# A change to a kernel

A Trainium2 kernel in raw Bass. Each change is traced through the code before it is run; then its result is given, and at the end why.

## The inputs

From the reference program:

~~~python
D_MODEL = 1024
BATCH = 1
SEQ = 512
DEPTH = 2
HEAD_DIM = 64
ROPE_THETA = 10000.0
EPS = 1e-6
N_MIXERS = 2
DIL_GROUPS = ((128, 1), (512, 4), (2048, 16))
N_DIL_GROUPS = len(DIL_GROUPS)
DIL_HEADS = D_MODEL // HEAD_DIM
DIL_WIDTH = DIL_HEADS * HEAD_DIM
DIL_IN = 3 * N_DIL_GROUPS * DIL_WIDTH + DIL_WIDTH
DIFF_HEADS = D_MODEL // HEAD_DIM // 2
DIFF_QK_DIM = HEAD_DIM
DIFF_V_DIM = 2 * HEAD_DIM
DIFF_WIDTH = DIFF_HEADS * DIFF_V_DIM
DIFF_QK_WIDTH = 2 * DIFF_HEADS * DIFF_QK_DIM
DIFF_IN = 2 * DIFF_QK_WIDTH + 2 * DIFF_WIDTH
Q_BLOCK = 128
N_DIL_LAYERS = (DEPTH + 1) // 2
N_DIFF_LAYERS = DEPTH // 2
MEM_LEN = 256
MIX_WIDTH = D_MODEL
ML_HEADS = 4
ML_WIDTH = MIX_WIDTH // 2
ML_HD = ML_WIDTH // ML_HEADS
ML_CHUNK = 64
RG_WIDTH = MIX_WIDTH - ML_WIDTH
RG_BLOCKS = 4
RG_BW = RG_WIDTH // RG_BLOCKS
RG_CONV = 4
RG_C = 8.0
IN_COLS = 4 * ML_WIDTH + 2 * ML_HEADS + 2 * RG_WIDTH
SW_HEADS = 16
SW_KV_HEADS = 4
SW_HD = D_MODEL // SW_HEADS
SW_WINDOW = 128
X_HEADS = 4
def setup_inputs(seed=0):
    out = dict(first_inputs(seed))
    for name, value in second_inputs(seed + 1).items():
        if name != "x":
            out[name + "_2"] = value
    return out
def setup_inputs(seed=0):
    import zlib
    import numpy as np
    out = dict(_drawn_inputs(seed))
    spreads = {}
    factors = {'diff_lambda_q2': 3.062,
     'diff_lambda_k2': 8.0,
     'ev_conv_b_2': 3.679,
     'ev_rg_ba_2': 8.0,
     'ev_rg_bx_2': 8.0,
     'od_sinks_2': 3.437,
     'g_mix_post_2': 4.487,
     'g_x_pre_2': 4.908,
     'g_x_post_2': 4.224,
     'g_mem_2': 3.17,
     'g_ff_pre_2': 4.633,
     'g_ff_post_2': 4.893}
    for name, (base, spread) in spreads.items():
        noise = np.random.default_rng([zlib.crc32(name.encode()), seed]).standard_normal(out[name].shape)
        drawn = base * np.exp(spread * noise) if base else spread * noise
        out[name] = __import__('jax').numpy.asarray(drawn.astype(out[name].dtype))
    for name, factor in factors.items():
        out[name] = (out[name] * factor).astype(out[name].dtype)
    return out
~~~

## The kernel

This version passes the check below. Parts that the changes do not touch are left out, as marked.

~~~python
import math
from contextlib import ExitStack
import numpy as np
import concourse.bass as bass
from concourse import mybir
F32 = mybir.dt.float32
F32R = mybir.dt.float32r
BF16 = mybir.dt.bfloat16
I32 = mybir.dt.int32
ALU = mybir.AluOpType
ACT = mybir.ActivationFunctionType
AX = mybir.AxisListType.X
S = 512
D = 1024
P = 128
KT = D // P
TT = S // P
# ... lines 18 to 42 left out
PHASE_TILES = [("dil", 80), ("dil_out", 8), ("diff", 32), ("diff_out", 8), ("ev", 25), ("ev_out", 8),
               ("x0", 24), ("x0_out", 8), ("ff0", 64), ("sw", 12), ("sw_out", 8),
# ... lines 45 to 62 left out
GAINS_POST = {"dil": 0, "diff": 1, "ev": 2, "sw": 3, "x0": 4, "x1": 5, "ff0": 6, "ff1": 7}
def build(nc, x, mem, positions, tiles, cols, post, consts, masks, maskd_in, rgw, out, upto="all"):
    ctx = ExitStack()
    with ctx:
        def sb(name, shape, dt=F32):
# ... lines 68 to 73 left out
        F = sb("F", [P, KT, S])
# ... lines 75 to 88 left out
        maskn = sb("maskn", [P, 768])
# ... lines 90 to 100 left out
        PS = ctx.enter_context(nc.psum_tensor("PS", [P, 8, 512], F32))
        SB0, SB1, TB0, TB1, OB, XB = 2, 3, 4, 5, 6, 7
        SV0 = 2
        Sps = PS[:, SB0:SB0 + 2, :].rearrange("p b n -> p (b n)")
        Tps = PS[:, TB0:TB0 + 2, :].rearrange("p b n -> p (b n)")
# ... lines 106 to 120 left out
        aux_taken = sem("aux_taken")
        scores_ready = sem("scores_ready")
        max_ready = sem("max_ready")
        exp_ready = sem("exp_ready")
        probs_ready = sem("probs_ready")
        pt_psum = sem("pt_psum")
        pt_ready = sem("pt_ready")
        pv_done = sem("pv_done")
        y_taken = sem("y_taken")
# ... lines 130 to 161 left out
        def wait(eng, s, value):
            if isinstance(value, int) and value <= 0:
                return
            eng.wait_ge(s, value)
        class Count:
            def __init__(self):
                self.n = {}
            def get(self, key):
                return self.n.get(key, 0)
            def add(self, key, k=1):
                self.n[key] = self.n.get(key, 0) + k
# ... lines 173 to 179 left out
        PLACES = (1, 0, 2, 3)
# ... lines 181 to 215 left out
        UNIT = {"dil": 0, "diff": 32, "ev": 64, "x0": 80, "sw": 96, "x1": 128}
        AUX = {"dil": 0, "diff": 72, "ev": 96, "sw": 100}
        READY = {"dil": 0, "diff": 24, "ev": 32, "sw": 36}
        LIN = {"dil": 0, "diff": 80, "ev": 112, "x0": 137, "sw": 153, "x1": 165}
        def wk(at, n=512):
            return work[:, at:at + n]
# ... lines 222 to 265 left out
        def xpt(k): return wk(12288 + 256 * (k % 2), 256)
        def sraw(a): return wk(512 * (a % 2))
        def svt(a): return wk(12288 + 512 * (a - 2))
        def skp(a): return wk(1024 + 1024 * a)
        def skm(a): return wk(1536 + 1024 * a)
        def sk(l, m): return (skp if l % 2 == m else skm)(l // 2)[64 * m:64 * m + 64, :]
# ... lines 272 to 278 stand in the diff
        YF = wk(8192, 4096).rearrange("p (t n) -> p t n", t=TT)
        def hidden(f): return F[:, 4 * (f % 2):4 * (f % 2) + 4, :]
        hid_hi7, hid_lo7 = F_parts[:, 0:4, :], F_parts[:, 4:8, :]
        def hs(a): return wk(7168 + 512 * (a % 2))
        def rows_hi(i): return forms[:, 2 * i, :].rearrange("p (k n) -> p k n", k=2)
        def rows_lo(i): return forms[:, 2 * i + 1, :].rearrange("p (k n) -> p k n", k=2)
# ... lines 285 to 322 left out
        def early(heads):
            first = [(0, t, k) for k in range(heads) for t in range(3)] + [(0, 3, k) for k in range(heads)]
            return first + [(0, t, k) for k in range(heads, 7) for t in range(TT)]
# ... lines 326 to 328 left out
        EV_EARLY += [(0, t, 7) for t in range(TT)]
        DIL_EARLY = early(7) + [(1, 0, 0), (1, 0, 1)] + [(0, t, 7) for t in range(TT)]
        DIFF_EARLY = [(0, t, k) for k in range(2) for t in range(2)] + [(0, 2, 0), (0, 2, 1)] + early(6)[6:15]
        DIFF_EARLY += [(0, 3, k) for k in range(4)] + [(0, t, 5) for t in range(3)] + [(0, 3, 4), (0, 3, 5)]
        DIFF_EARLY += [(1, 0, k) for k in range(4)] + [(0, t, 6) for t in range(TT)]
        DIFF_EARLY += [(1, 0, 4), (1, 0, 5)] + [(0, t, 7) for t in range(TT)]
# ... lines 335 to 340 stand in the diff
        REGION = (2, 6, 4, 2, 4, 6, 4)
        REGION_FREE = (-3, -1, 0, 1, 3, 2, 5)
        block = ctx.enter_context(nc.Block())
        @block.sync
        def _(sp):
            def load(n, s, again=True, at=None):
                at = n if at is None else at
                src = tiles[at] if isinstance(at, int) else tiles[bass.ds(at, 1)].rearrange("a p n -> (a p) n")
                for h in range(2):
# ... lines 350 to 352 left out
                    sp.dma_start(raw[:, s, hc], src[:, hc]).then_inc(loaded[s][h], 16)
            def ff_loads(l):
                b, at = BASE[f"ff{l}"], FIRST_LOAD[f"ff{l}"]
                for q, g in enumerate(FF_GROUPS):
                    for j in range(4):
                        dst = raws[PLACES[j]]
                        for h in range(2):
# ... lines 360 to 368 left out
                            sp.dma_start(dst[:, hc], tiles[at + 4 * q + j][:, hc])\
# ... lines 370 to 378 left out
            sp.dma_start(maskn[:, :], masks).then_inc(masks_in, 16)
# ... lines 380 to 382 left out
            def swap_halves(src, a, evac):
                sp.wait_ge(lin_evac, evac)
                for at in range(0, P, 32):
                    to = at ^ 32
                    sp.dma_start(swp(a)[to:to + 32, :], src[at:at + 32, :]).then_inc(halves_swapped[a % 2], 16)
# ... lines 388 to 411 left out
            b = BASE["sw"]
# ... lines 413 to 422 left out
            for m in range(12):
                if m >= 6:
                    swap_halves(sraw(m), m, LIN["sw"] + m + 1)
# ... lines 426 to 428 left out
                if m in (2, 3):
                    sp.wait_ge(aux_taken, AUX["sw"] + m - 1)
# ... lines 431 to 433 left out
                else:
                    swap_halves(sraw(m), m, LIN["sw"] + m + 1)
# ... lines 436 to 439 left out
        def _(pool):
            def rest(n, slot, src, weights=None):
                for h in range(2):
# ... lines 443 to 446 left out
                    nc.gpsimd.tensor_tensor(w_of(wl, slot)[:, hc], src[:, hc], w_of(wh, slot)[:, hc].bitcast(F32),
# ... lines 448 to 462 left out
            in_units = BASE["sw"] + 9
            rests(N_D, BASE["ff0"])
            ff_rests(0)
            rests(BASE["sw"], in_units)
            for t in range(7):
                n = in_units + t
                rest(n, slot_of(n), raws[load_of(n) % 2], weights=UNIT["sw"] + 4 * t + 4)
# ... lines 470 to 472 left out
        def _(pe):
# ... lines 474 to 480 left out
            def feature_tile(n, slot, bank, lin, width=S, first_u=None, taken=lin_evac, leaves=False, at=0):
                wait(pe, taken, lin - 1)
# ... lines 483 to 516 left out
            def first_tiles(n, u0, taken=y_copied, evacuated=None, banks=PLAIN):
                half_tiles(n, 0, u0, banks, [(0, 0, KT), (1, 0, KT), (2, 0, KT), (3, 0, 4)])
                pe.wait_ge(taken, c.get("out") if evacuated is None else evacuated)
# ... lines 520 to 522 left out
            def scores(U, parts, ahead=1):
                wait(pe, max_ready, U + 1 - ahead)
                for o, q, k, first, last in parts:
                    ins = nc.tensor.matmul(o, q, k, start=first, stop=last)
                ins.then_inc(scores_ready, 1)
            def transposes(U, ps, srcs, ahead=1):
                wait(pe, pt_ready, U + 1 - ahead)
                pe.wait_ge(probs_ready, U + 1)
                for n, a in enumerate(srcs):
                    last = nc.tensor.transpose(ps[:, n * P:(n + 1) * P], a, ident)
                last.then_inc(pt_psum, 1)
            def chain(out, pairs):
                for n, (a, b) in enumerate(pairs):
                    last = nc.tensor.matmul(out, a, b, start=n == 0, stop=n == len(pairs) - 1)
                return last
            def tok_block(n, slot0, K, banks, u0=None, free=None, rows=None, t0=0):
                xh, xl = rows or (uh, ul)
                for j in range(K // 2):
                    slot = (slot0 + j) % G_RING
                    for t, b in enumerate(banks):
                        if free is not None and j == 0:
                            wait(pe, y_evac, free(t))
# ... lines 545 to 589 left out
            def out_projection(name, begun=0, mem=False, free=None):
# ... lines 591 to 596 left out
                if free is not None:
                    pe.wait_ge(y_taken, free)
# ... lines 599 to 605 left out
                def turn_rows():
                    pe.wait_ge(y_copied, c.get("out") - 4)
# ... lines 608 to 611 left out
            def dil_scores(A, ap, n, banks=(SB0, SB1), ahead=1):
                lo, hi = max(n - 1, 0) * P, (n + 1) * P
                heads = [slice(0, 64), slice(64, 128)]
                parts = [(PS[:, banks[h], lo - (n - 1) * P:2 * P],
                          dq(ap, 0)[h64, n * P:hi], dk(ap, 0)[h64, lo:hi], True, True)
                         for h, h64 in enumerate(heads)]
                parts += [(PS[32 * r:32 * r + 32, banks[h], 128 + g * P:128 + g * P + hi // 4],
                           dq(ap, g)[h64, n * P + 32 * r:n * P + 32 * r + 32], dk(ap, g)[h64, r:hi:4], True, True)
                          for g in (1, 2) for r in range(4) for h, h64 in enumerate(heads)]
                scores(A * 4 + n, parts, ahead)
            def dil_transposes(A, n):
                wait(pe, pt_ready, A * 4 + n)
                pe.wait_ge(probs_ready, A * 4 + (n + 1))
                for b in range(4):
                    for h in range(2):
                        last = nc.tensor.transpose(PS[:, TB0 + h, b * P:(b + 1) * P], dsm(n)[:, h, b * P:(b + 1) * P],
                                                   ident)
                last.then_inc(pt_psum, 1)
            def dil_pv(A, ap):
                wait(pe, y_taken, A)
                pe.wait_ge(aux_taken, A * 9 + 9)
                pe.wait_ge(pt_ready, A * 4 + 4)
                heads = [slice(0, 64), slice(64, 128)]
                for n in range(TT):
                    for h, h64 in enumerate(heads):
                        last = nc.tensor.matmul(PS[h64, OB, n * P:(n + 1) * P], dv(ap, 0)[:, n, h64],
                                                dpt[:, n, h, P:2 * P], start=n == 0, stop=False)
                last.then_inc(pv_done, 1)
                for n in range(1, TT):
                    for h, h64 in enumerate(heads):
                        last = nc.tensor.matmul(PS[h64, OB, n * P:(n + 1) * P], dv(ap, 0)[:, n - 1, h64],
                                                dpt[:, n, h, 0:P], start=False, stop=False)
                last.then_inc(pv_done, 1)
                for g in (1, 2):
                    for r in range(4):
                        for h, h64 in enumerate(heads):
# ... lines 648 to 651 left out
                    last.then_inc(pv_done, 1)
            def dil_stage(L, A, par):
                ap = 1 - par
                first = isinstance(L, int) and L == 0
                for j in range(10):
# ... lines 657 to 666 left out
                    if A is not None and j < 8 and j % 2 == 0:
                        if j == 0:
                            pe.wait_ge(aux_taken, A * 9 + 6)
# ... lines 670 to 674 left out
                    if L is not None and j >= 7:
                        a = j - 1
                        pe.wait_ge(lin_evac, L * 10 + (a + 1))
                        wait(pe, aux_taken, L * 9 if a == 6 else L * 9 + a)
                        for t in range(TT):
                            src = dvt(a)[:, t * P:(t + 1) * P] if a == 6 else dvt(a)[:, t::4]
                            last = nc.tensor.transpose(PS[:, XB, t * P:(t + 1) * P], src, ident)
                        last.then_inc(aux_ready, 1)
            def dil_last(A, par):
                ap, n, u0 = 1 - par, BASE["dil_out"], 8 * (c.add("u") - 1)
                pe.wait_ge(aux_taken, A * 9 + 6)
# ... lines 686 to 688 left out
                pe.wait_ge(aux_taken, AUX["diff"])
# ... lines 690 to 715 left out
            def diff_transposes(A, p, u):
                if u == 3 and not (isinstance(A, int) and A in (0, 7)):
                    pe.wait_ge(head_done, A)
                transposes(A * 4 + (UNIT["diff"] + u), PS[:, TB0, :],
                           [fsm(u)[:, 0, m * P:(m + 1) * P] for m in range(u + 1)])
            def diff_values(A, p, u):
                pe.wait_ge(pt_ready, A * 4 + (UNIT["diff"] + u + 1))
                if u == 0:
                    pe.wait_ge(y_taken, A + 7)
                    pe.wait_ge(aux_taken, A * 3 + (AUX["diff"] + 3))
                chain(PS[:, fo_bank(p), u * P:(u + 1) * P],
                      [(fpt(u)[:, m * P:(m + 1) * P], fv(p)[:, m, :]) for m in range(u + 1)]).then_inc(pv_done, 1)
            def diff_outputs(A):
                pe.wait_ge(y_taken, A + 9)
                if isinstance(A, int) and A == 7:
                    pe.wait_ge(head_done, A)
                for t in range(TT):
                    last = nc.tensor.transpose(PS[:, TB0, t * P:(t + 1) * P], fon[:, t, :], ident)
                last.then_inc(head_tr, 1)
            def diff_scores(A, p, u):
                w = (u + 1) * P
                scores(A * 4 + (UNIT["diff"] + u),
                       [(PS[:, SB0 + m, 0:w], fq(p)[64 * m:64 * m + 64, u * P:w], fk(p)[64 * m:64 * m + 64, 0:w], True, True)
                        for m in range(2)])
            def diff_stage(L, A, par):
                ap = 1 - par
                former = A is not None and not (isinstance(A, int) and A == 0)
                for j in range(4):
# ... lines 744 to 757 left out
                    if A is not None:
                        if j == 0:
                            if isinstance(A, int) and A == 0:
                                pe.wait_ge(lin_evac, LIN["diff"] + 4)
                            pe.wait_ge(aux_taken, A * 3 + (AUX["diff"] + 2))
# ... lines 763 to 768 left out
                    if former and j == 3:
                        pe.wait_ge(pt_ready, A * 4 + (UNIT["diff"] + 3))
                        diff_outputs(A - 1)
            def diff_last():
# ... lines 773 to 777 left out
                pe.wait_ge(aux_taken, AUX["ev"])
# ... lines 779 to 793 left out
                pe.wait_ge(max_ready, 7 * 4 + (UNIT["diff"] + 4))
# ... lines 795 to 815 left out
            def attend(name, units, between=None, tiles=None):
                U = UNIT[name]
                def values(n):
                    pe.wait_ge(pt_ready, U + n + 1)
                    wait(pe, y_taken, units[n]["y_before"])
                    for out, pairs in units[n]["values"]:
                        last = chain(out, pairs)
                    last.then_inc(pv_done, 1)
                def unit_scores(n):
                    if "tile" in units[n]:
                        pe.wait_ge(lin_evac, units[n]["tile"])
                    if "turned" in units[n]:
                        pe.wait_ge(aux_taken, units[n]["turned"])
                    if units[n].get("keys") is not None:
                        pe.wait_ge(units[n]["keys"], 32)
                    scores(U + n, units[n]["scores"], ahead=1 if n == 0 else units[n].get("ahead", 2))
                if between is not None:
                    between(-2)
                    between(-1)
                if tiles is not None:
                    tiles(0)
                unit_scores(0)
                if tiles is not None:
                    tiles(1)
                unit_scores(1)
                if tiles is not None:
                    tiles(2)
                for n, un in enumerate(units):
                    if n + 2 < len(units):
                        unit_scores(n + 2)
                    if between is not None:
                        between(n)
                    transposes(U + n, PS[:, TB0 + n % 2, :], un["probs"], ahead=2)
                    if n >= 1:
                        values(n - 1)
# ... lines 851 to 856 stand in the diff
                    if m == 0:
                        first_tiles(b, u_ev, banks=MOVED)
                    elif m >= 4:
                        feature_tile(b + m, slot_of(b + m), m % 2, LIN["ev"] + m, leaves=m == 24)
                def rg_gates(q):
                    pe.wait_ge(conv_ready, q + 1)
                    wait(pe, rg_evac, q)
# ... lines 864 to 866 left out
                U = UNIT["ev"]
                def ml_scores(k):
                    h, n = k // 4, k % 4
                    pe.wait_ge(lin_evac, LIN["ev"] + 11 + 4 * h)
                    scores(U + k, [(PS[:, 4, 0:(n + 1) * P], eq(h)[:, n * P:(n + 1) * P], ek(h)[:, 0:(n + 1) * P],
                                    True, True)])
                def ml_transposes(k):
                    transposes(U + k, PS[:, 5, :], [esm(k)[:, m * P:(m + 1) * P] for m in range(k % 4 + 1)])
                def ml_values(k):
                    h, n = k // 4, k % 4
                    pe.wait_ge(pt_ready, U + k + 1)
                    if n == 0:
                        pe.wait_ge(y_taken, 16 + h)
                        pe.wait_ge(aux_taken, AUX["ev"] + h + 1)
                    chain(PS[:, 6, n * P:(n + 1) * P], [(ev_(h)[:, m, :], ept(k)[:, m * P:(m + 1) * P])
                                                        for m in range(n + 1)]).then_inc(pv_done, 1)
                for m in range(25):
# ... lines 884 to 899 left out
                    if m >= 12 and m % 4 == 0:
                        h = m // 4 - 3
                        pe.wait_ge(lin_evac, LIN["ev"] + m)
                        wait(pe, aux_taken, AUX["ev"] + h)
# ... lines 904 to 917 left out
                pe.wait_ge(aux_taken, AUX["ev"] + 4)
# ... lines 919 to 934 left out
            def cross(l, u0):
# ... lines 936 to 940 left out
                pe.wait_ge(y_copied, c.get("out"))
# ... lines 942 to 961 left out
                attend(name, [dict(scores=[(PS[:, SB0 + n % 2, 0:MEM], xq(2 * h + m)[:, n * P:(n + 1) * P],
                                            xk(2 * h + m), m == 0, m == 1) for m in range(2)],
                                   tile=L0 + 8 + 2 * h + 2,
                                   probs=[xsm(4 * h + n)[:, m * P:(m + 1) * P] for m in range(2)],
                                   y_before=Y0[name] + 4 * h + n - 1,
                                   values=[(PS[:, o_bank(n), d * P:(d + 1) * P],
# ... lines 968 to 1034 left out
            if on("sw"):
                b = BASE["sw"]
                first_tiles(b, u_sw, taken=y_evac, evacuated=FF_Y0[0] + 57)
                for m in (4, 5):
                    feature_tile(b + m, slot_of(b + m), m % 2, LIN["sw"] + m)
                    a = m - 2
                    pe.wait_ge(lin_evac, LIN["sw"] + a + 1)
# ... lines 1042 to 1045 left out
                def quarter(n):
# ... lines 1047 to 1050 left out
                    if q == 0 and m > 6:
                        pe.wait_ge(lin_evac, LIN["sw"] + m)
# ... lines 1053 to 1057 left out
                            last.then_inc(rows_read, 1)
                    if q == 3:
                        last.then_inc(tile_used, 1)
                def sw_unit(t, n):
                    l, lo = t // 2, max(n - 1, 0) * P
                    w = (n + 1) * P - lo
# ... lines 1064 to 1075 stand in the diff
                                   spt(n)[:, (m * nt + e) * P:(m * nt + e + 1) * P]) for e in range(nt)])
                                for m in range(2)])
                u_out = 8 * (c.add("u") - 1)
                def between(n):
                    if n < 22:
                        quarter(n + 2)
                        if n == -1:
                            pe.wait_ge(lin_evac, LIN["sw"] + 6)
                        return
                    if n == 22:
# ... lines 1086 to 1092 stand in the diff
        @block.scalar
        def _(act):
            c = Count()
            def split(n, slot, raw_slot, loads, ring, used=None):
                wait(act, tile_used, n + (1 - ring) if used is None else used)
                for h in range(2):
# ... lines 1099 to 1101 left out
            def split_g(n):
                if n >= n_tiles:
                    return
                src, s, loads, sums = form_source(n)
# ... lines 1106 to 1109 left out
                for h in range(2):
# ... lines 1111 to 1113 left out
                    nc.scalar.activation(w_of(wh, slot)[:, hc], src[:, hc], ACT.Copy).then_inc(hi_ready, 1)
# ... lines 1115 to 1124 left out
            def norm_squares(src, nt, first=False, waits=True):
                for t in range(nt) if isinstance(nt, int) else nt:
                    if first:
                        act.wait_ge(x_in[t], 16)
                    elif src is H and waits:
                        act.wait_ge(h_tile, c.add("h"))
                    nc.scalar.activation(junk, src[:, t, :], ACT.Square, accum_out=stat[:, t:t + 1])
# ... lines 1132 to 1138 left out
            def half_hi(gain, half, banks=PLAIN):
                for k in range(KT):
                    if k % 4 < 2:
                        act.wait_ge(tr_ready, c.add("tr"))
                    else:
                        act.wait_ge(u_ready, c.get("u") + k - 1)
# ... lines 1145 to 1150 left out
            def split_read_rows(k0, k1):
                for k in range(k0, k1):
                    act.wait_ge(rows_read, c.get("rows") + k + 1)
# ... lines 1154 to 1226 left out
                last_tokens(b + 8, square, gain, mem_of, banks)
            def ask_gain(name):
                k = GAINS_POST[name]
                act.dma_start(gB[:, :], post[k].partition_broadcast(P)).then_inc(gain_in, 16)
            def exps(U, parts):
                act.wait_ge(max_ready, U + 1)
# ... lines 1233 to 1241 stand in the diff
                wait(act, gate_ready, used_gate)
                nc.scalar.activation(dst, PS[:, bank, :], ACT.Copy, scale=scale)
                nc.scalar.activation(dexp, PS[:, bank, :], ACT.Tanh, scale=0.5)
                nc.scalar.drain().then_inc(lin_evac, 1)
            def take(n, dst, bank, bias=None, width=S):
                act.wait_ge(tile_used, n + 1)
                if bias is None:
                    nc.scalar.activation(dst, PS[:, bank, 0:width], ACT.Copy).then_inc(lin_evac, 1)
                else:
                    nc.scalar.activation(dst, PS[:, bank, 0:width], ACT.Identity, bias=bias).then_inc(lin_evac, 1)
# ... lines 1252 to 1272 left out
            def dil_pt(A, n):
                act.wait_ge(pt_psum, A * 4 + (n + 1))
                wait(act, pv_done, A * 4)
                nc.scalar.activation(dpt[:, n, :, :].rearrange("p h c -> p (h c)"), Tps, ACT.Copy).then_inc(pt_ready, 1)
            def dil_stage(L, A, par):
                for j in range(10):
# ... lines 1279 to 1287 left out
                    if j < 6:
                        wait(act, aux_taken, L * 9 + (j - 1))
                        take(L * 10 + j, draw(j), j if isinstance(L, int) and L == 0 and j < 4 else j % 2)
                    elif j < 9:
                        wait(act, aux_ready, L * 3 + 1 if j == 8 else L * 3)
                        take(L * 10 + j, dvt(j), j % 2)
                    else:
                        if isinstance(L, int) and L == 7:
                            act.wait_ge(y_taken, 6)
# ... lines 1297 to 1302 left out
            def dil_last(A):
# ... lines 1304 to 1313 left out
                act.wait_ge(y_taken, 7)
# ... lines 1315 to 1319 left out
                act.wait_ge(y_taken, 8)
# ... lines 1321 to 1331 left out
            def diff_exps(A, p, u):
                exps(A * 4 + (UNIT["diff"] + u),
                     [(fsm(u)[:, m, 0:(u + 1) * P], negmax(u)[:, m:m + 1],
                       den(u)[:, 1:2] if m else fden(p)[:, u:u + 1]) for m in range(2)])
            def diff_pt(A, u):
                pt(A * 4 + (UNIT["diff"] + u), fpt(u)[:, 0:(u + 1) * P], PS[:, TB0, 0:(u + 1) * P])
            def diff_stage(L, A, par):
                ap = 1 - par
                former = A is not None and not (isinstance(A, int) and A == 0)
                for j in range(4):
# ... lines 1342 to 1354 left out
                    if j < 2:
                        act.wait_ge(aux_taken, L * 3 + (AUX["diff"] - 2 + j))
# ... lines 1357 to 1368 left out
            def diff_squares(A, p, last=False):
                act.wait_ge(pv_done, A * 4 + (UNIT["diff"] + 4))
# ... lines 1371 to 1418 left out
            if on("ev"):
                b = BASE["ev"]
                def ev_tile(m):
# ... lines 1422 to 1433 left out
                    elif m % 4 == 3:
                        wait(act, aux_ready, READY["ev"] + m // 4 - 2)
# ... lines 1436 to 1441 left out
                def ml_exps(k):
                    h, n = k // 4, k % 4
                    wait(act, pt_psum, UNIT["ev"] + k - 2)
# ... lines 1445 to 1449 left out
                def ml_pt(k):
                    w = (k % 4 + 1) * P
                    pt(UNIT["ev"] + k, ept(k)[:, 0:w], PS[:, 5, 0:w])
                def head_hi(p0, p1):
                    for p in range(p0, p1):
                        act.wait_ge(rows_read, c.get("rows") + min(p + 1, KT - 1))
# ... lines 1456 to 1508 left out
                act.wait_ge(y_taken, 16 + 3)
# ... lines 1510 to 1515 left out
                act.wait_ge(y_taken, 16 + 4)
# ... lines 1517 to 1521 left out
            def cross(l):
# ... lines 1523 to 1536 left out
                def ex(k):
                    exps(UNIT[name] + k, [(xsm(k), negmax(k)[:, 0:1], den(k)[:, 0:1])])
# ... lines 1539 to 1549 left out
                for k in range(16):
                    if k < 15:
                        ex(k + 1)
                    pt(UNIT[name] + k, xpt(k), PS[:, TB0 + k % 2, 0:MEM])
                    if k in (6, 7, 10, 11, 14, 15):
                        row = 2 * (k // 4 - 1) + k % 2
                        act.wait_ge(y_taken, Y0[name] + 4 * (row // 2) + 4)
                        split_input(row, row + 1)
                ask_gain(name)
                act.wait_ge(y_taken, Y0[name] + 16)
                if on(name + "_out"):
                    out_projection(name + "_out", ("g_ff_pre", 8 * l), rows=6)
            def mlp(l):
                b, f0, h0 = BASE[f"ff{l}"], 32 * l, (7 * STRASSEN + 4) * l
                ask_gain(f"ff{l}")
                def rows(f, i, src, added=None):
# ... lines 1566 to 1571 left out
                    nc.scalar.activation(rows_hi(i), src, ACT.Copy).then_inc(hid_hi, 1)
# ... lines 1573 to 1620 left out
            if on("sw"):
                b = BASE["sw"]
                for m in range(6):
                    if m:
                        split_g(b + m + 3)
                    if m >= 4:
                        act.wait_ge(aux_taken, AUX["sw"] + m - 3)
                    take(b + m, svt(m) if m in (2, 3) else sraw(m), m if m < 4 else m % 2)
                def ex(k):
                    w = P if k % 4 == 0 else 2 * P
                    act.wait_ge(max_ready, UNIT["sw"] + k + 1)
                    for m in range(2):
                        nc.scalar.activation(ssm(k)[:, m, 0:w], ssm(k)[:, m, 0:w], ACT.Exp, scale=-1.0,
                                             bias=negmax(k)[:, m:m + 1], accum_out=den(k)[:, m:m + 1])
                        nc.scalar.activation(sinkx(k)[:, m:m + 1], negmax(k)[:, m:m + 1], ACT.Exp,
# ... lines 1636 to 1642 stand in the diff
                    for h in range(*heads):
                        act.wait_ge(rows_read, c.get("rows") + h + 1)
                        nc.scalar.activation(uh[:, h, :], F[:, h, :], ACT.Copy).then_inc(uh_ready, 1)
                ex(0)
                for k in range(32):
                    if k < 31:
                        ex(k + 1)
                    w, m = P if k % 4 == 0 else 2 * P, 6 + k // 4
# ... lines 1651 to 1657 stand in the diff
                c.add("rows", KT - 1)
                ask_gain("sw")
                split_g(BASE["sw_out"] + 4)
                act.wait_ge(y_taken, Y0["sw"] + 8)
                split_input(7, KT)
            if on("sw_out"):
# ... lines 1664 to 1669 left out
        def _(dve):
# ... lines 1671 to 1674 left out
            def rsqrt(out, var, n, between=None):
# ... lines 1676 to 1680 left out
                if between is not None:
                    between()
# ... lines 1683 to 1697 left out
            def norm_row(src, t, n_rms, at=0):
                dve.wait_ge(rms_ready, n_rms)
                inverse(inv[:, t:t + 1], rms[:, t:t + 1], nms[:, t:t + 1], cor[:, t:t + 1])
                v.tensor_scalar(xn[:, at + t, :], src[:, t, :], inv[:, t:t + 1], None, ALU.mult).then_inc(xn_ready, 1)
            def norm_rows(src, rows=range(TT), at=0):
                for t in rows:
                    norm_row(src, t, c.add("rms"), at)
# ... lines 1705 to 1716 left out
            def last_tokens(scaled, gain, mem_of=None, again=False, banks=PLAIN):
                at = c.get("rms")
# ... lines 1719 to 1741 left out
            def last_blocks(added, times_gain, gain):
                at = c.get("rms")
# ... lines 1744 to 1793 left out
            def mask_max(U, parts, buffers=2):
                dve.wait_ge(scores_ready, U + 1)
                wait(dve, pt_psum, U + 1 - buffers)
                if not isinstance(U, int):
                    v.memset(dspare, 0.0)
                for sm, ps, mask, scale, out, start in parts:
                    v.tensor_tensor_reduce(sm, ps, mask, -scale, start, ALU.add, ALU.min, out)
                v.drain().then_inc(max_ready, 1)
            def sw_cos(m):
                dve.wait_ge(lin_evac, LIN["sw"] + m + 1)
                v.tensor_tensor(stmp, sraw(m), scos, ALU.mult)
            def sw_sin(dst, m):
                n_swap = 32 + m // 2 + 1 - (m > 3)
                dve.wait_ge(halves_swapped[m % 2], n_swap * 64)
                v.tensor_tensor(dst, swp(m), ssin, ALU.mult)
            def sw_turned(dst):
                v.tensor_tensor(dst, stmp, dst, ALU.subtract)
                v.drain().then_inc(aux_taken, 1)
            def sw_turn(dst, m):
                sw_sin(dst, m)
                step()
                sw_turned(dst)
            def turn(dst, src, a, n_lin, n_swap, tmp, by_residue=False, between=None):
# ... lines 1817 to 1821 left out
                v.tensor_tensor(placed(tmp), plain(src), plain(cosT), ALU.mult)
                if between is not None:
                    between()
                dve.wait_ge(halves_swapped[a % 2], n_swap * 64)
                v.tensor_tensor(placed(dst), plain(swp(a)), plain(sinT), ALU.mult)
                step()
                v.tensor_tensor(dst, tmp, dst, ALU.subtract)
                v.drain().then_inc(aux_taken, 1)
            def silu(dst, g, e, n):
                dve.wait_ge(lin_evac, n)
                v.scalar_tensor_tensor(dst, e, 1.0, g, ALU.add, ALU.mult)
# ... lines 1833 to 1860 left out
            def dil_consume(L, a, par):
# ... lines 1862 to 1864 left out
                else:
                    dve.wait_ge(aux_ready, L * 3 + (a - 5))
                    v.tensor_copy(dv(par, a - 6).rearrange("p t n -> p (t n)"), PS[:, XB, :]).then_inc(aux_taken, 1)
            def dil_result(A, ap):
                dve.wait_ge(pv_done, A * 4 + 4)
                dst = F[:, A, :] if isinstance(A, int) else \
                    F[:, bass.ds(A, 1), :].rearrange("p a n -> p (a n)")
                v.tensor_tensor(dst.rearrange("p (n i r) -> p n r i", n=TT, r=4),
                                PS[:, OB, :].rearrange("p (n r i) -> p n r i", n=TT, r=4),
                                dgate(ap).rearrange("p (n i r) -> p n r i", n=TT, r=4), ALU.mult).then_inc(y_taken, 1)
            def dil_max(A, n, banks=(SB0, SB1)):
                mask_max(A * 4 + n, [(dsm(n)[:, h, :], PS[:, banks[h], :], maskd[:, 512 * n:512 * n + 512], 0.125,
# ... lines 1877 to 1928 left out
            def diff_norm(A, p, between=None):
# ... lines 1930 to 1933 left out
                rsqrt(stat[:, 8:12], s, 4, between)
# ... lines 1935 to 1945 left out
            def diff_scaled(A, p):
# ... lines 1947 to 1949 left out
                v.drain().then_inc(y_taken, 1)
            def diff_result(A, p):
                dve.wait_ge(head_tr, A + 1)
                dst = F[:, A, :] if isinstance(A, int) else \
                    F[:, bass.ds(A, 1), :].rearrange("p a n -> p (a n)")
                v.scalar_tensor_tensor(dst, PS[:, TB0, :], subcol, fgate(p), ALU.mult, ALU.mult)
                v.drain().then_inc(head_done, 1)
            def diff_max(A, u):
                w = (u + 1) * P
                mask_max(A * 4 + (UNIT["diff"] + u),
                         [(fsm(u)[:, m, 0:w], PS[:, SB0 + m, 0:w], maskn[:, 512 - w:512], 0.125,
                           negmax(u)[:, m:m + 1], BIG) for m in range(2)])
            def diff_weights(A, p, u):
                w = (u + 1) * P
                dve.wait_ge(exp_ready, A * 4 + (UNIT["diff"] + u + 1))
# ... lines 1965 to 1973 left out
            def diff_rotate(L, a, par, between=None):
                turn((fk if a else fq)(par), fraw(a), a, L * 4 + (LIN["diff"] + a + 1), L + 25, ftmp, between=between)
            def diff_values_in(A, p):
                dve.wait_ge(aux_ready, A + (READY["diff"] + 1))
                v.tensor_copy(fv(p).rearrange("p t n -> p (t n)"), PS[:, XB, :]).then_inc(aux_taken, 1)
            def diff_stage(L, A, par):
# ... lines 1980 to 1991 left out
                if A is not None:
                    diff_max(A, 1)
                    diff_weights(A, ap, 1)
                    if former:
                        diff_norm(A - 1, par, between=lambda: diff_max(A, 2))
# ... lines 1997 to 2001 left out
                diff_rotate(L, 1, par, between=None if A is None else lambda: last_max(L, A))
# ... lines 2003 to 2008 left out
            def diff_last():
# ... lines 2010 to 2024 left out
                diff_norm(6, 0, between=weights_2_max_3)
# ... lines 2026 to 2045 left out
            if on("ev"):
# ... lines 2047 to 2052 left out
                def conv(q):
                    dve.wait_ge(lin_evac, L0 + q + 1)
                    wait(dve, rg_evac, q)
# ... lines 2056 to 2110 left out
                def ml_diagonals():
                    dve.wait_ge(act_step, 3)
                    for h in range(ML_H):
                        for n in range(TT):
                            ns = slice(n * P, n * P + P)
                            v.tensor_tensor(eD(h)[:, ns], eA[h][:, ns], maskn[:, 384:512], ALU.add)
                    v.drain().then_inc(dve_step, 1)
                def ml_probs(k):
                    h, n = k // 4, k % 4
                    w, U = (n + 1) * P, UNIT["ev"] + k
                    dve.wait_ge(exp_ready, U + 1)
                    dve.wait_ge(scores_ready, U + 1)
# ... lines 2123 to 2134 left out
                def ml_values_in(h):
                    dve.wait_ge(aux_ready, READY["ev"] + h + 1)
                    v.tensor_copy(ev_(h).rearrange("p t n -> p (t n)"), PS[:, 7, :]).then_inc(aux_taken, 1)
                def ml_result(h):
                    dve.wait_ge(pv_done, UNIT["ev"] + 4 * h + 4)
                    v.scalar_tensor_tensor(F[:, h, :], F[:, h, :], 1.0, PS[:, 6, :], ALU.add, ALU.mult)
                    v.drain().then_inc(y_taken, 1)
# ... lines 2142 to 2196 left out
            def angles():
# ... lines 2198 to 2200 left out
                for dst, turn, quarter in ((ssin, 0.0, 0.0), (scos, 0.25, math.pi / 2)):
# ... lines 2202 to 2206 left out
                    v.scalar_tensor_tensor(dst, srr, -6.28125, sang, ALU.mult, ALU.add)
                    step()
                    v.scalar_tensor_tensor(dst, srr, -(2 * math.pi - 6.28125), dst, ALU.mult, ALU.add)
                    step()
                    v.tensor_scalar(dst, dst, quarter, math.pi, ALU.add, ALU.min)
                    step()
                    v.tensor_scalar(dst, dst, -math.pi, None, ALU.max)
                v.drain().then_inc(dve_step, 1)
            def cross(l):
# ... lines 2216 to 2232 left out
                def mx(k):
                    mask_max(UNIT[name] + k, [(xsm(k), PS[:, SB0 + k % 2, 0:MEM], maskn[:, 0:MEM], 1.0 / 16,
                                               negmax(k)[:, 0:1], BIG)], buffers=3)
                def result(k):
                    h, n = k // TT, k % TT
                    dve.wait_ge(pv_done, UNIT[name] + k + 1)
                    v.tensor_copy(F[:, 2 * h:2 * h + 2, n * P:(n + 1) * P],
                                  PS[:, o_bank(k), 0:256].rearrange("p (d n) -> p d n", d=2)).then_inc(y_taken, 1)
                mx(0)
                for k in range(16):
                    if k < 15:
                        mx(k + 1)
                    dve.wait_ge(exp_ready, UNIT[name] + k + 1)
# ... lines 2246 to 2248 left out
                    if k >= 2:
                        result(k - 2)
# ... lines 2251 to 2253 left out
                result(14)
                split_lo(4, 5)
                result(15)
                split_lo(5, 6)
                out_projection(("g_ff_pre", 8 * l), rows=6)
            def mlp(l):
                b = BASE[f"ff{l}"]
                f0, k0, hi0 = 32 * l, c.get("bank"), (7 * STRASSEN + 4) * l
# ... lines 2262 to 2272 left out
                def low_rows(f, i):
                    h = hidden(f)
                    src = {0: h[:, 0:2, 0:256], 3: h[:, 2:4, 0:256], 6: h[:, 2:4, 256:512]}.get(i)
                    dve.wait_ge(hid_hi, hi0 + 7 * f + i + 1)
                    v.tensor_tensor(rows_lo(i), rows_sum(i) if src is None else src, rows_hi(i).bitcast(F32),
# ... lines 2278 to 2300 left out
                def take(f, i):
                    dve.wait_ge(tile_used, b + FF_AT[f"d{f}"] + i + 1)
                    region = PS[:, REGION[i]:REGION[i] + 2, :]
                    into = {0: (6, 4, 5), 1: (4,), 2: (5,)}.get(i, (i,)) if f >= DIRECT else (i,)
# ... lines 2305 to 2358 left out
                else:
                    at = c.get("rms")
# ... lines 2361 to 2369 left out
            if on("sw"):
                dve.wait_ge(act_step, 5)
                for a in range(5):
                    if a in (2, 3):
                        dve.wait_ge(aux_ready, READY["sw"] + a - 1)
                        v.tensor_copy(sv[:, :, (a - 2) * P:(a - 1) * P],
                                      PS[:, SV0 + a, :].rearrange("p (t n) -> p t n", t=TT)).then_inc(aux_taken, 1)
                    else:
                        sw_cos(a)
                        sw_turn(skp(a) if a < 2 else sq_(a - 4), a)
# ... lines 2380 to 2386 stand in the diff
                    dve.wait_ge(pv_done, UNIT["sw"] + 4 * t + 4)
                    v.tensor_copy(F[:, t, :], PS[:, OB, :]).then_inc(y_taken, 1)
                sw_cos(5)
                mx(0)
                for k in range(32):
# ... lines 2392 to 2394 left out
                    dve.wait_ge(exp_ready, UNIT["sw"] + k + 1)
                    v.tensor_tensor(rdn(k), den(k), sinkx(k), ALU.add)
                    step()
                    v.reciprocal(rdn(k), rdn(k))
                    step()
                    for m in range(2):
                        v.tensor_scalar(ssm(k)[:, m, 0:w], ssm(k)[:, m, 0:w], rdn(k)[:, m:m + 1], None, ALU.mult)
                    v.drain().then_inc(probs_ready, 1)
# ... lines 2403 to 2416 stand in the diff
                v.drain()
                split_lo(7, KT)
            if on("sw_out"):
                out_projection(("g_mem", 8), 1, begun=True)
            if on("x1"):
                cross(1)
# ... lines 2423 to 2488 left out
def lay_out(a):
# ... lines 2490 to 2496 left out
    for n, (kind, w, p, q) in enumerate(tile_list()):
        w = W[w]
        if kind == "f":
            src = w[:, p:p + P] if q is None else np.concatenate([w[:, p:p + 64], w[:, q:q + 64]], axis=1)
            tiles[n] = src.reshape(KT, P, P).transpose(1, 0, 2).reshape(P, TILE)
# ... lines 2502 to 2566 left out
~~~

## The check

Each version is built for the chip and then run in the instruction-level simulator with its race detector on. The run must end, and the outputs must be finite and agree with the reference within bounds. A version can fail by a data race, a semaphore race, a deadlock, NaN or inf, wrong values, a read of memory that it has not written, or a refusal by the build. The simulator fills memory that was never written with NaN and refuses most reads of bytes that still belong to an earlier tile. The race detector takes semaphore waits and drains, with what follows from them, as order. Queue order serves between TensorE's matmuls and transposes, except in the row-tile case below; on another engine it does not order a compute instruction's write after an earlier compute instruction's read, whatever the distance. It also counts as data races, when nothing orders them, two engines on one PSUM bank and 32-partition quadrant, reads included; two matmuls from different row tiles of one tiling mode into one bank and quadrant; and two Pool instructions in which different Q7 cores both read or both write the same 16 partitions, the cores being counted from each operand's start partition. A wait on an engine's compute instruction covers its earlier compute instructions. Most reads of SBUF or PSUM bytes last written under another tensor's name are refused, padding included.

## Change 1, to the kernel above

~~~diff
--- before.py
+++ after.py
@@ -272,7 +272,7 @@
         def sq_(t): return wk(3072 + 512 * t)
         sv = wk(7168, 1024).rearrange("p (t n) -> p t n", t=TT)
         def ssm(k): return wk(8192 + 512 * (k % 3)).rearrange("p (c n) -> p c n", c=2)
-        def spt(k): return wk(13312 + 512 * (k % 2))
+        def spt(k): return wk(13312 + 512 * (k % 4))
         stmp = wk(10240)
         scos, ssin, sang, srr = eA
         srot = wk(11264)
@@ -335,6 +335,7 @@
         def fo_bank(p): return (OB, TB1)[p]
         def o_bank(k): return (OB, XB)[k % 2]
         def sw_bank(k): return SB0 if k >= 24 else (SB0, 0)[k % 2]
+        def sw_at(k): return 256 * (k % 2) if k >= 24 else 0
         xn = wk(8192, 4096).rearrange("p (t n) -> p t n", t=TT)
         Y0 = {"x0": 20, "sw": 36, "x1": 44}
         FF_Y0 = [0, 57]
@@ -851,6 +852,42 @@
                 if between is not None:
                     between(len(units))
                 values(len(units) - 1)
+            def attend_in_pairs(name, units, between):
+                U = UNIT[name]
+                def values(n):
+                    pe.wait_ge(pt_ready, U + n + 1)
+                    wait(pe, y_taken, units[n]["y_before"])
+                    for out, pairs in units[n]["values"]:
+                        last = chain(out, pairs)
+                    last.then_inc(pv_done, 1)
+                def unit_scores(n):
+                    pe.wait_ge(aux_taken, units[n]["turned"])
+                    if units[n]["keys"] is not None:
+                        pe.wait_ge(units[n]["keys"], 32)
+                    scores(U + n, units[n]["scores"], ahead=1 if n == 0 else 2)
+                def turn_probs(n):
+                    transposes(U + n, PS[:, TB0 + n % 2, :], units[n]["probs"], ahead=2)
+                between(-2)
+                between(-1)
+                unit_scores(0)
+                unit_scores(1)
+                for n in range(0, len(units), 2):
+                    if n + 2 < len(units):
+                        unit_scores(n + 2)
+                        if n:
+                            unit_scores(n + 3)
+                    between(n)
+                    if n == 0:
+                        unit_scores(3)
+                    turn_probs(n)
+                    between(n + 1)
+                    turn_probs(n + 1)
+                    if n:
+                        values(n - 2)
+                        values(n - 1)
+                between(len(units))
+                values(len(units) - 2)
+                values(len(units) - 1)
             if on("ev"):
                 b = BASE["ev"]
                 def ev_tile(m):
@@ -1064,12 +1101,11 @@
                     nt = w // P
                     k = 4 * t + n
                     return dict(
-                        scores=[(PS[:, sw_bank(k) + m, 0:w], sq_(t)[64 * m:64 * m + 64, n * P:(n + 1) * P],
+                        scores=[(PS[:, sw_bank(k) + m, sw_at(k):sw_at(k) + w], sq_(t)[64 * m:64 * m + 64, n * P:(n + 1) * P],
                                  sk(l, m)[:, lo:lo + w], True, True) for m in range(2)],
                         keys=keys_mirrored[l // 2] if t % 4 == 0 and n == 0 else None,
                         probs=[ssm(k)[:, m, e * P:(e + 1) * P] for m in range(2) for e in range(nt)],
                         y_before=Y0["sw"] + t,
-                        ahead=1 if k > 24 else 2,
                         turned=AUX["sw"] + t + 5,
                         values=[(PS[64 * m:64 * m + 64, OB, n * P:(n + 1) * P],
                                  [(sv[:, lo // P + e, 64 * l:64 * l + 64],
@@ -1086,7 +1122,7 @@
                         pe.wait_ge(lin_evac, LIN["sw"] + 12)
                     at = (0, 1, 3, 4, 6, 9, 11, 13, 15, 17, 18, 22)[n - 22:n - 20]
                     begin(BASE["sw_out"], u_out, SW_EARLY[at[0]:at[1]], MOVED_MEM)
-                attend("sw", [sw_unit(t, n) for t in range(8) for n in range(TT)], between)
+                attend_in_pairs("sw", [sw_unit(t, n) for t in range(8) for n in range(TT)], between)
                 begin(BASE["sw_out"], u_out, SW_EARLY[22:34], MOVED_MEM)
             if on("ff1"):
                 mlp(1, cross(1, out_projection("sw_out", 2, True)))
@@ -1233,9 +1269,9 @@
                 for n, (sm, bias, d) in enumerate(parts):
                     last = nc.scalar.activation(sm, sm, ACT.Exp, bias=bias, scale=-1.0, accum_out=d)
                 nc.scalar.drain().then_inc(exp_ready, 1)
-            def pt(U, dst, src):
+            def pt(U, dst, src, buffers=2):
                 act.wait_ge(pt_psum, U + 1)
-                wait(act, pv_done, U - 1)
+                wait(act, pv_done, U + 1 - buffers)
                 nc.scalar.activation(dst, src, ACT.Copy).then_inc(pt_ready, 1)
             def gate_tile(n, dst, dexp, bank, used_gate, scale=1.0):
                 act.wait_ge(tile_used, n + 1)
@@ -1636,7 +1672,7 @@
                                              bias=col("sinks", 2 * (k // 4) + m))
                     nc.scalar.drain().then_inc(exp_ready, 1)
                 def split_heads(k):
-                    heads = {20: (0, 1), 21: (1, 3), 22: (3, 4), 23: (4, 5), 26: (5, 6), 30: (6, 7)}.get(k)
+                    heads = {20: (0, 1), 21: (1, 3), 22: (3, 4), 23: (4, 5), 27: (5, 6), 31: (6, 7)}.get(k)
                     if heads is None:
                         return
                     act.wait_ge(y_taken, Y0["sw"] + heads[1])
@@ -1651,7 +1687,7 @@
                     if m < 12 and k % 4 == 1:
                         act.wait_ge(aux_taken, AUX["sw"] + m - 1)
                         take(b + m, sraw(m), XB)
-                    pt(UNIT["sw"] + k, spt(k)[:, 0:2 * w], PS[:, TB0 + k % 2, 0:2 * w])
+                    pt(UNIT["sw"] + k, spt(k)[:, 0:2 * w], PS[:, TB0 + k % 2, 0:2 * w], buffers=4)
                     if m <= 12 and k % 4 == 1:
                         split_g(b + m + 3)
                     split_heads(k)
@@ -2380,7 +2416,7 @@
                 def mx(k):
                     w = P if k % 4 == 0 else 2 * P
                     s0 = 2 * (k // 4)
-                    mask_max(UNIT["sw"] + k, [(ssm(k)[:, m, 0:w], PS[:, sw_bank(k) + m, 0:w], maskn[:, 768 - w:768],
+                    mask_max(UNIT["sw"] + k, [(ssm(k)[:, m, 0:w], PS[:, sw_bank(k) + m, sw_at(k):sw_at(k) + w], maskn[:, 768 - w:768],
                                                0.125, negmax(k)[:, m:m + 1], nsink[:, s0 + m:s0 + m + 1])
                                               for m in range(2)], buffers=3)
                 def result(t):
@@ -2403,14 +2439,13 @@
                     t = k // 4 + 1
                     if k % 4 == 0 and t < 8:
                         sw_sin(sq_(t), 4 + t)
-                    if k % 4 == 1:
-                        if t > 1:
-                            result(t - 2)
-                        if t < 8:
-                            sw_turned(sq_(t))
+                    if k % 4 == 1 and t < 8:
+                        sw_turned(sq_(t))
+                    if k % 4 == 2 and t > 1:
+                        result(t - 2)
                     if k % 4 == 3 and t < 7:
                         sw_cos(5 + t)
-                    heads = {21: (0, 1), 22: (1, 2), 23: (2, 3), 26: (3, 4), 27: (4, 5), 28: (5, 6), 30: (6, 7)}.get(k)
+                    heads = {21: (0, 1), 22: (1, 2), 23: (2, 3), 26: (3, 4), 27: (4, 5), 28: (5, 6), 31: (6, 7)}.get(k)
                     if heads is not None:
                         split_lo(*heads)
                 result(7)
~~~

### Trace

1. The hunks in order.
- `spt(k)` goes from two 512-column buffers to four: `work` columns 13312 to 15359.
- `sw_at(k)` is new: column 0 for k below 24, then `256 * (k % 2)`.
- `attend_in_pairs` is a new PE driver. It uses `scores_ready`, `max_ready`, `probs_ready`, `pt_psum`, `pt_ready`, `pv_done`, `y_taken`, `aux_taken` and the units' `keys`, with score banks 0 to 3, TB0/TB1 and OB.
- `sw_unit` places its scores at `sw_at(k)` and drops `ahead=1 if k > 24 else 2`.
- The call to `attend("sw", ...)` becomes `attend_in_pairs`.
- `pt` gains `buffers`. The sw call passes 4, so its wait is `pv_done` of U-3.
- ACT `split_heads` moves trips 26 and 30 to 27 and 31.
- DVE `mx` reads at `sw_at(k)`.
- DVE `result(t - 2)` moves from `k % 4 == 1` to `k % 4 == 2`, and `split_lo(6, 7)` moves from 30 to 31.

2. PE order, unrolled (S = scores, T = transposes, V = values).
- Start: between(-2), between(-1), S0, S1.
- n=0: S2, between(0), S3, T0, between(1), T1.
- n=2: S4, S5, between(2), T2, between(3), T3, V0, V1.
- n=22: S24, S25, between(22), T22, between(23), T23, V20, V21.
- n=30: no scores; between(30), T30, between(31), T31, V28, V29; then between(32), V30, V31.

3. Can S(n+3) deadlock? With `ahead=2` it waits for `max_ready` of U+n+2, so mx(n+1). DVE runs that in trip n, where `mask_max(... buffers=3)` needs `scores_ready` for unit n+1 and `pt_psum` covering T(n-2). Take n=2: S5 needs mx(3), which needs S3 and T0, both issued earlier. Probs(1) comes before mx(3) and needs ex(1), which follows ex(0) on ACT. For n=22, S25 needs mx(23), which needs S23 (pair 20) and T20. All of these precede S25, so there is no cycle.

4. Is `spt` reuse safe? pt(k) waits for `pv_done` of U+k-3, which covers V(k-4), the last reader of `spt(k-4)`. At k=4, V0 is issued in pair 2, before T4. At k=31, V27 is issued in pair 28. T(n+1) waits for pt(n-1), which needs V(n-5), and that is issued one or two pairs back. The ring agrees with its wait. The other users of columns 14336 to 15359 and the size of `work` are left out.

5. Does `result` still meet the values? At k=6, t=2, so result(0) needs `pv_done` for V3. V3 comes in pair 4 after T5, and T5 needs only probs(5), from an earlier trip. V4 is in pair 6 and waits for `y_taken` of 37, supplied by result(0). Pair 6's T7 also comes after DVE trip 6. At the end, result(6) at k=30 needs V27 in pair 28, and V28 is in pair 30. No circular wait appears, and OB is handed over by `y_before`.

6. Do the tile waits still fit? between(4t'+1) finishes tile 6+t' before T(4t'+1), and ACT takes that tile in trip 4t'+1. S(4t) in pair 4t-2 waits for `turned`, produced by DVE trip 4t-3, whose mx(4t-2) reads scores from pair 4t-4. For t=1, S4 follows T1 on PE and DVE trip 1 needs S2, already issued. These close on the unrolled order.

7. Do the moved row splits match their results? ACT at 27 waits for `y_taken` of Y0+6, from result(5) at DVE trip 26. ACT at 31 needs result(6), from trip 30. DVE's split of rows 6 at trip 31 follows probs(31), so T31 can run and ACT can reach its trip 31. Whether between(31) reads row 6 early depends on `SW_EARLY`, which is left out.

8. Score banks below unit 24: even units use banks 2 and 3, odd units use 0 and 1. S(n+2) and S(n+3) are in different banks. S(n+2) waits for mx(n), the last reader of its own banks, and S(n+3) waits for mx(n+1). PE writes and DVE reads stay ordered.

9. Score banks from unit 24: `sw_bank(k)` returns SB0 for both parities, so all units use banks 2 and 3. Even units are at column 0, odd ones at column 256. The columns are disjoint (256 + 256 = 512 per bank), but does anything separate the engines?
- S24 ends with `scores_ready` of U+25. That admits mx(24), whose only other wait is `pt_psum` of U+22.
- mx(24) reads `PS[:, 2, 0:128]` and `PS[:, 3, 0:128]` on all 128 partitions.
- S25 follows immediately on PE. Its wait is `max_ready` of U+24, satisfied by mx(23), not mx(24). It writes banks 2 and 3 at 256:512, on all four quadrants.
The removed `ahead=1` for k above 24 made S25 wait for mx(24).

10. Could some other path order the pair? For mx(24) after S25, DVE would need a signal issued by PE after S25. Before mx(24), trip 22 holds the `exp_ready` wait for ex(22), which depends on mx(22); and result(4), which waits for V19 of pair 20. The row splits there concern `rows_read` from quarter(23) at the latest, issued in between(21). All precede S24. For S25 after mx(24), its only wait is the one above. Neither direction is ordered by the printed lines.

11. The next pair repeats it. S26 waits for mx(24) and writes banks 2 and 3 at column 0, while mx(25) reads the same banks at column 256. S27 waits for mx(25), while mx(26) reads. The Trainium skill, in its PSUM page, says collisions are by bank and 32-partition quadrant, that disjoint columns do not help, and that the chip raises `PSUM_COLLISION` instead of stalling. The check counts the same thing as a data race.

12. Does `start=True` on S25 harm S24's numbers? It clears only written-bits of the bank. S24's matmuls are single-shot with `stop=True`, and their data remains. Values are therefore not the first failure.

13. Weighing: no deadlock follows from the printed lines, and the ring and result waits close. The fault met first is the unordered bank access between S25's matmuls and mx(24)'s DVE read, repeated through unit 31. The forecast is a data race, by PSUM bank conflict.

Verdict before the run: it fails with a data race (chance of passing: 4 in 100).

### Result

The version failed with a data race.

~~~text
PsumBankConflict: PSUM bank conflict (core 0): DVE READ(PS) and the earlier PE WRITE(PS) both use PSUM bank 2, partitions 0-31, and nothing orders them: the earlier instruction is PE instruction #8982 and engine DVE is only synchronized with PE instructions through #8981.
Prior Instruction I-12256 :  PE Matmult wait:S[max_ready]>=120 out=[dt.float32@PS_set+1280:[[4096, 128], [1, 256]]] in=[dt.float32@work_set+2560:[[16384, 64], [1, 256]], dt.float32@work_set+6272:[[16384, 64], [1, 128]]] start_tensor_calc=True stop_tensor_calc=True tile_size=(64, 128) tile_position=(0, 0) 
Current Instruction I-24189 : DVE TENSOR_TENSOR_REDUCE_ADD_MIN wait:S[pt_psum]>=118 out=[dt.float32@work_set+8192:[[16384, 128], [1, 128]], dt.float32@stat_set+32:[[368, 128], [1, 1]]] in=[dt.float32@PS_set+1024:[[4096, 128], [1, 128]], dt.float32@maskn_set+640:[[768, 128], [1, 128]], dt.float32@stat_set+120:[[368, 128], [1, 1]], -0.125] isa_opcode=174 verify=True op_name=TENSOR_TENSOR_REDUCE_ADD_MIN rd1_en=True subdim=0 shape=CustomDveShape.TTSS imm2=0.0 row=1 perf_max=0 stateful=False 
~~~

## Trying a fix

Step 9 found it. PE #8982, I-12256, is S25's first matmul: bank 2 from column 256, waiting for `max_ready` 120, so mx(23). DVE I-24189 is mx(24), reading column 0 under `pt_psum` 118. Units above 24 need `ahead=1` again.

~~~diff
--- before.py
+++ after.py
@@ -865,5 +865,5 @@
                     if units[n]["keys"] is not None:
                         pe.wait_ge(units[n]["keys"], 32)
-                    scores(U + n, units[n]["scores"], ahead=1 if n == 0 else 2)
+                    scores(U + n, units[n]["scores"], ahead=1 if n == 0 or n > 24 else 2)
                 def turn_probs(n):
                     transposes(U + n, PS[:, TB0 + n % 2, :], units[n]["probs"], ahead=2)
~~~

S25 to S31 now each follow the previous unit's maximum. S(n+3) needs mx(n+2), in DVE trip n+1; that needs S(n+2), T(n-1) and ex(n), all reachable before S(n+3), and the results and row splits of trips 22 to 28 rest on earlier pairs, so no deadlock follows. The remaining risk is `between(32)`, which now precedes V30: if `MOVED_MEM`, left out, names TB0, pt(30) may be unordered. That is the smaller likelihood. Chance of passing: 80 in 100.

The patched version passed the check.

The run confirms that the one-condition patch removes the data race and closes without deadlock; the patched version was not run on a chip. It cures the fault, and each added wait guards a real same-bank pair. It gives up the two-ahead scores above unit 24, so `sw_at` now buys nothing and could go. The doubt about `between(32)` and `MOVED_MEM` was a guess at left-out lines; no conflict was reported.

## Why change 1 failed

The deciding rule, in the stated check and on the Trainium skill's PSUM page, is one bank and 32-partition quadrant: disjoint columns do not separate two engines. `sw_at(k)` moves odd units within the banks that `sw_bank(k)` already gives both parities.

Before the change, `ahead=1 if k > 24 else 2` protected these lines, since each later write waited for the preceding unit's read.

By the PSUM page a chip would be harmed if the accesses overlap: `PSUM_COLLISION`, status 1004 and mostly wrong data for the reader.

The trace in hindsight. Step 9 decided it, and step 10 rightly finds no other path, though its remark on row splits rests on left-out lines.

Three inexact statements, all harmless. Step 4 says V(n-5) is "issued one or two pairs back"; n-5 is the second value of pair n-4, so it is exactly two back. Step 5 says that T5 "needs only probs(5)"; `transposes` with `ahead=2` also makes it wait for `pt_ready` 96+5+1-2 = 100, which is pt(3), from an earlier ACT trip. Step 10 says that the only wait of S25 is the one on `max_ready`; `unit_scores` also waits for `aux_taken` of 100+6+5 = 111, which DVE trip 21 supplies. That wait lies before mx(24), so it gives no order either.

Step 11's later pairs recount correctly, but the failing run did not reach them. Steps 6 and 7 lean on left-out `quarter` and `SW_EARLY` lines. The patched version keeps the paired loop, the four `spt` buffers and the moved results and splits, and it passed the check. The doubts in steps 4 and 7 therefore hid no second fault that the check reports, though no run tested those hunks alone.

To carry over. When a change drops a one-ahead wait and places two PSUM buffers in separate columns of one bank, compute which read each write's semaphore value covers: where the PE write and the DVE read of the other half share a quadrant, a wait must order the two, in one direction or the other.
